# A change to a kernel

A Trainium2 kernel in raw Bass. Each change is traced through the code before it is run; then its result is given, and at the end why.

## The inputs

From the reference program:

~~~python
D_MODEL = 1024
BATCH = 1
SEQ = 512
DEPTH = 1
D_MIX = D_MODEL
D_ATTN = D_MIX // 2
D_LRU = D_MIX - D_ATTN
HEAD_DIM = 64
N_ATTN_HEADS = D_ATTN // HEAD_DIM
N_LRU_BLOCKS = 8
LRU_BLOCK = D_LRU // N_LRU_BLOCKS
CONV_WIDTH = 4
LRU_C = 8.0
Q_BLOCK = 128
N_GROUPS = 4
EXPERTS_PER_GROUP = 4
N_EXPERTS = N_GROUPS * EXPERTS_PER_GROUP
TOP_K_IN_GROUP = 2
D_EXPERT = D_MODEL // 2
LN_EPS = 1e-5
RMS_EPS = 1e-6
NEG_INF = -1e30
DEEPNORM_ALPHA = (2.0 * DEPTH) ** 0.25
DEEPNORM_BETA = (8.0 * DEPTH) ** -0.25
D_IN = 3 * D_ATTN + N_ATTN_HEADS + 2 * D_LRU
_first_inputs = first_inputs
_narrow_inputs = first_inputs
GRID_W = 64
CTX_LEN = 256
NA_HEADS = 8
NA_WIN_R = 8
NA_WIN_C = 16
GQA_HEADS = 8
GQA_KV_HEADS = 2
ROPE_THETA = 10000.0
N_EXPERTS_2 = 32
TOP_K = 4
D_FF = D_MODEL
SWIGLU_LIMIT = 7.0
SWIGLU_ALPHA = 1.702
EXPERT_BLOCK = 128
NORM_EPS = 1e-6
NA_WIDTH = NA_HEADS * HEAD_DIM
GQA_WIDTH = GQA_HEADS * HEAD_DIM
GQA_KV_WIDTH = GQA_KV_HEADS * HEAD_DIM
def setup_inputs(seed=0):
    out = dict(first_inputs(seed))
    for name, value in second_inputs(seed + 1).items():
        if name != "x":
            out[name + "_2"] = value
    return out
def setup_inputs(seed=0):
    import zlib
    import numpy as np
    out = dict(_drawn_inputs(seed))
    spreads = {}
    factors = {'ctx_2': 6.953,
     'c_ctx_2': 2.818,
     'b_mod_2': 8.0,
     'g_pre_mix_2': 8.0,
     'g_post_mix_2': 8.0,
     'g_pre_ffn_2': 8.0,
     'g_post_ffn_2': 28.038,
     'rpb_2': 51.382,
     'g_qnorm_2': 8.0,
     'g_knorm_2': 8.0,
     'b_router_2': 47.466,
     'b_gu_2': 43.319,
     'b_dn_2': 64.0}
    for name, (base, spread) in spreads.items():
        noise = np.random.default_rng([zlib.crc32(name.encode()), seed]).standard_normal(out[name].shape)
        drawn = base * np.exp(spread * noise) if base else spread * noise
        out[name] = __import__('jax').numpy.asarray(drawn.astype(out[name].dtype))
    for name, factor in factors.items():
        out[name] = (out[name] * factor).astype(out[name].dtype)
    return out
~~~

## The kernel

This version passes the check below. Parts that the changes do not touch are left out, as marked.

~~~python
from collections import namedtuple
from contextlib import ExitStack, contextmanager
import concourse.bass as bass
from concourse import mybir
F32 = mybir.dt.float32
F32R = mybir.dt.float32r
I32 = mybir.dt.int32
U32 = mybir.dt.uint32
ALU = mybir.AluOpType
ACT = mybir.ActivationFunctionType
AX = mybir.AxisListType
P = 128
D = 1024
KD = D // P
T = 512
TT = T // P
# ... lines 17 to 21 left out
ALPHA = 2.0 ** 0.25
NEG = -1e30
SLOTS = 6
HI_SLOTS = 3
AHEAD = 2
CHUNK = 2048
# ... lines 28 to 33 stand in the diff
    return eng.matmul(out, a[1], b[0], start=False, stop=stop)
def chain(eng, sem):
    count = [0]
    def link(ins):
        count[0] += 1
        ins.then_inc(sem, 1)
        eng.wait_ge(sem, count[0])
# ... lines 41 to 43 left out
    before = nc.snapshot_sems()
# ... lines 45 to 50 left out
def sems(nc, ctx, prefix, *names):
    return namedtuple("Semaphores", names)(*[nc.alloc_semaphore(name=f"{prefix}_{n}") for n in names])
def stream_sems(nc, ctx, prefix, k, used=None, after=None, offset=0, more_hi=(), slots=SLOTS):
    s = Parts()
    s.hi_made = nc.alloc_semaphore(name=f"{prefix}_hi_made")
    s.lo_made = nc.alloc_semaphore(name=f"{prefix}_lo_made")
    s.chunk_used = used if used is not None else nc.alloc_semaphore(name=(f"{prefix}_chunk_used"))
    s.after, s.offset, s.ahead, s.ahead_landed = after, offset, 0, ()
# ... lines 59 to 61 left out
    s.landed = [nc.alloc_semaphore(name=(f"{prefix}_landed{i}")) for i in range(slots)]
# ... lines 63 to 65 left out
def load_chunk(sp, k, s, src, c, per=0, j=0):
    slots = len(s.raw)
    if per or c >= slots:
        sp.wait_ge(s.chunk_used, used_by(s, c - slots, per, j))
# ... lines 70 to 72 left out
    sp.dma_start(dst, src).then_inc(s.landed[c % slots], 16)
def load_ahead(nc, k, block, name, srcs):
    if not srcs:
        return
    here = nc.alloc_semaphore(name=f"{name}_ahead")
# ... lines 78 to 82 left out
def landed(eng, s, c, per=0, j=0):
    slots = len(s.raw)
# ... lines 85 to 90 left out
    eng.wait_ge(s.landed[c % slots], (per // slots) * 16 * j + 16 * (c // slots + 1))
def make_hi(act, k, s, c, per=0, j=0, whole=False):
    landed(act, s, c, per, j)
    if whole:
        act.wait_ge(s.hi_made, per * j + c)
        act.sem_inc(s.hi_made, 1)
# ... lines 97 to 100 left out
def make_lo(dve, k, s, c, per=0, j=0, whole=False):
    dve.wait_ge(s.hi_made, per * j + c + 1)
    if whole:
        dve.wait_ge(s.lo_made, per * j + c)
        dve.sem_inc(s.lo_made, 1)
# ... lines 106 to 108 left out
def chunk_halves(pe, k, s, c, width, per=0, j=0):
# ... lines 110 to 116 left out
    rows = [("conv_w", a["conv_w"].rearrange("o w (j p) -> (o w j) p", p=P)),
            ("conv_b", a["conv_b"].rearrange("o (j p) -> (o j) p", p=P)),
            ("b_rg", a["b_rg"].rearrange("o (j p) -> (o j) p", p=P)),
            ("b_ig", a["b_ig"].rearrange("o (j p) -> (o j) p", p=P)),
            ("lam", a["lru_lambda"].rearrange("o (j p) -> (o j) p", p=P)),
            ("g_lru", a["g_lru"].rearrange("o (j p) -> (o j) p", p=P)),
# ... lines 123 to 139 left out
class Modulation:
    def __init__(self, nc, name, jobs, acc, pairs, slots, early):
        self.jobs, self.acc, self.pairs, self.slots = jobs, acc, pairs, slots
        self.s = sems(nc, None, name, "acc", "summed", "reduced", "chain", "put", "rows_turned", "rows_made")
        self.landed = [nc.alloc_semaphore(name=f"{name}_landed{i}") for i in range(len(slots))]
# ... lines 145 to 148 left out
        self.place = [c % len(slots) if c < first else early + (c - first) % (len(slots) - early) for c in range(total)]
    def use(self, c):
        return self.place[:c].count(self.place[c])
    def ready(self, u):
        return [i for i in range(len(self.jobs)) if u >= 0 and u * MOD_PER <= KD * i + KD - 1 < (u + 1) * MOD_PER]
    def load(self, pool, c):
        slot, n = self.place[c], self.use(c)
        if n:
            pool.wait_ge(self.s.acc, [b for b in range(c) if self.place[b] == slot][-1] + 1)
        _, w, _, piece = self.jobs[c // KD][0:4]
        src = w[0, c % KD * P:(c % KD + 1) * P, piece * D:(piece + 1) * D]
        pool.dma_start(self.slots[slot], src).then_inc(self.landed[slot], 16)
    def accumulate(self, k, dve, u):
        for c in range(u * MOD_PER, min((u + 1) * MOD_PER, len(self.place))):
            i, kd = c // KD, c % KD
            acc, chunk, cond = self.acc[i % NACC], self.slots[self.place[c]], self.jobs[i][0]
            scale = k.silu[:, KD * cond + kd:KD * cond + kd + 1]
            dve.wait_ge(self.landed[self.place[c]], 16 * (self.use(c) + 1))
# ... lines 167 to 183 left out
    def put(self, k, dve, jobs):
        for i in jobs:
            _, _, block, piece, kind, target, gain, _ = self.jobs[i]
            at = block * NBIAS + piece * KD
            bias, total = k.bias_cols[:, at:at + KD], k.small[:, 96 + KD * (i % 2):96 + KD * (i % 2) + KD]
            pair = k.psum[:, self.pairs[i % 2]:self.pairs[i % 2] + 2, :].rearrange("p b (m n) -> p (b m) n", n=P)
            dve.wait_ge(self.s.summed, i + 1)
            dve.tensor_reduce(total, pair, AX.X, ALU.add).then_inc(self.s.reduced, 1)
            dve.wait_ge(self.s.reduced, i + 1)
            if kind == "plain":
                dve.tensor_tensor(target, total, bias, ALU.add).then_inc(self.s.put, 1)
                continue
            ins = dve.scalar_tensor_tensor(out=target, in0=total, scalar=1.0, in1=bias, op0=ALU.add, op1=ALU.add)
            if kind == "gain":
                ins.then_inc(self.s.chain, 1)
                dve.wait_ge(self.s.chain, sum(job[4] == "gain" for job in self.jobs[:i + 1]))
# ... lines 200 to 205 left out
    def copy_rows(self, k, act):
        n = len(self.jobs)
        act.wait_ge(self.s.rows_turned, 1)
        act.activation(k.arena[0:n * KD, ROWS_AT:ROWS_AT + P], k.psum[0:n * KD, 6, 0:P], ACT.Copy).then_inc(self.s.rows_made, 1)
    def store_rows(self, k, sp):
        sp.wait_ge(self.s.rows_made, 1)
        for i, job in enumerate(self.jobs):
            k.mod_stores += 1
            sp.dma_start(job[7].rearrange("o (k p) -> (o k) p", p=P),
                         k.arena[i * KD:(i + 1) * KD, ROWS_AT:ROWS_AT + P]).then_inc(k.mod_stored, 16)
ZEROS_AT = 24596
def first_in(nc, k, a, xn, u, chunks, whole, ada, acc, later, held):
    rows, nrows = column_rows(a)
    outs = [(n, use, i) for n, ch in enumerate(chunks) for use in ch["uses"]
            for i in range(TT if use["kind"] == "T" else 2)]
    after = [sum(o[0] <= n for o in outs) for n in range(len(chunks))]
# ... lines 222 to 230 left out
    PAIRS, TURN = (2, 4), (6, 7, 2, 3, 4, 5, 6, 7)
    with stage(nc) as ctx:
# ... lines 233 to 370 left out
        def _(act):
# ... lines 372 to 381 left out
            for i in range(KD):
# ... lines 383 to 385 left out
                act.activation(whole[i % 2], k.psum[:, TURN[i], :], ACT.Identity, bias=k.mod["sh1"][:, i:i + 1],
                               scale=k.mod["sc1"][:, i:i + 1]).then_inc(s.whole, 1)
# ... lines 388 to 403 left out
        def _(dve):
            link = chain(dve, s.chain)
            def accumulate(i, kd):
                c, kk = NQ * i + kd // 2, kd % 2
                chunk = ada[c].rearrange("p (k n) -> p k n", k=2)[:, kk, :]
                scale = k.silu[:, kd:kd + 1]
# ... lines 410 to 419 left out
            def put(i, name, extra):
                pair = k.psum[:, PAIRS[i]:PAIRS[i] + 2, :].rearrange("p b (m n) -> p (b m) n", n=P)
# ... lines 422 to 474 left out
def normalise(nc, k, name, src, ntt, width, dst, centre, eps, gain=None, bias=None, store=None, gate=None):
    halves = width // 512
    with stage(nc) as ctx:
        s = sems(nc, ctx, name, "rows", "chain", "ready", "root", "done", "stored")
# ... lines 479 to 549 left out
def column_chunk(w, first, width=256):
# ... lines 551 to 747 left out
def attend(nc, k, name, spec, probs, turned, make, first=(), ahead=()):
# ... lines 749 to 774 left out
    logits = k.psum[:, 0:4, :].rearrange("p (b a) n -> p b (a n)", b=2)
    with stage(nc) as ctx:
# ... lines 777 to 887 left out
        def _(dve):
# ... lines 889 to 891 left out
            def find_max(u):
                h, t = u // TILES, u % TILES
                dve.wait_ge(s.scored, u + 1)
                if spec.bias is not None:
                    part, bias = spec.bias(logits[:, u % 2, :], h, t)
# ... lines 897 to 907 left out
            def scale(u):
# ... lines 909 to 945 left out
    spec.splits, spec.bias, spec.late = False, None, {}
# ... lines 947 to 958 left out
        rows = slice(HD * (h % 2), HD * (h % 2) + HD)
# ... lines 960 to 1049 left out
def block_one_mixer(nc, k, a):
    w_1, w_2 = a["w_ada"], a["w_mod_2"]
    g_ffn = col(k, "g_ffn", 0, KD)
    mod, gate = k.mod, k.gate_rows
# ... lines 1054 to 1059 left out
    arena = k.arena
    def beside_in(nc):
        acc = [k.rows[:, 0, :], k.rows[:, 1, :], k.pair[:].rearrange("p a n -> p (a n)"), arena[:, 23060:23060 + D]]
        slots = [arena[:, c:c + D] for c in (16384, 17408, 0, 1024, 2048, 3072)]
# ... lines 1064 to 1110 left out
    branches.whole = [x[:, j, :] for x in (o, lru) for j in range(4)]
# ... lines 1112 to 1115 left out
    branches.columns = (k.mod_turned, k.mod_columns.rearrange("c (j p) -> (c j) p", p=P))
    spare = k.ring[:, 0:2, :].rearrange("p a (b n) -> p (a b) n", n=D)
    u = k.ring[:, 2:4, :].rearrange("p a (b n) -> p (a b) n", n=T)
    rows = [k.rows[:, 0, :]] + [k.ring[:, 4 + i // 2, D * (i % 2):D * (i % 2) + D] for i in range(4)]
# ... lines 1120 to 1133 left out
def project_and_normalise(nc, k, name, first, mixed, weights, tmp, upper, lower, last, rows, routers, xn, u):
    W = sum(ws.shape[1] for ws, _ in routers)
    router, bias = router_weights(k, W), router_bias(k, W)
# ... lines 1137 to 1144 left out
    with stage(nc) as ctx:
        s = sems(nc, ctx, name, "rows", "router", "last", "w_hi", "w_lo", "multiplied", "emptied", "chain", "squared1", "inverted1",
                 "rooted1", "mixed", "squared2", "inverted2", "rooted2", "done", "turned", "put", "scored", "stored", "m_hi", "m_lo", "b_squared", "b_summed",
                 "meant1", "meant2", "columns", "summed", "b_inverted", "b_rooted", "half", "part")
# ... lines 1149 to 1240 left out
        def _(act):
            def square(t, src, out, total, done):
                act.activation(out, src, ACT.Square, accum_out=total[:, t:t + 1]).then_inc(done, 1)
            def root(t, inv, out, ready, done):
# ... lines 1245 to 1250 left out
            def branch_in(t):
# ... lines 1252 to 1254 left out
                act.activation(tmp[:, t % 2, :], x_rows(k.psum[:, 0:2, :]), ACT.Copy,
                               scale=branch_root[:, 2 * t:2 * t + 1]).then_inc(s.part, 1)
            def spread(t, meant, minus, out, total, done):
                act.wait_ge(meant, t + 1)
# ... lines 1259 to 1276 left out
            if first:
                for kk in range(KD):
                    if kk % 2 == 0:
                        act.activation(hi[kk // 2], raw[kk // 2], ACT.Copy).then_inc(s.w_hi, 1)
                    act.activation(mixed[0][kk], first.whole[kk], ACT.Copy, scale=first.gain[kk]).then_inc(s.m_hi, 1)
                for part, squares in zip(first.parts, first.squares):
                    act.activation(squares, part, ACT.Square).then_inc(s.b_squared, 1)
# ... lines 1284 to 1331 left out
        def _(dve):
            link = chain(dve, s.chain)
            def invert(t, src, scale, eps, inv, ready):
                link(dve.tensor_scalar(inv[:, t:t + 1], src, scale, eps, ALU.mult, ALU.add))
                dve.reciprocal(inv[:, t:t + 1], inv[:, t:t + 1]).then_inc(ready, 1)
            def mean(t, total, minus, meant):
                dve.tensor_scalar(minus[:, t:t + 1], total[:, t:t + 1], -1.0 / D, None, ALU.mult).then_inc(meant, 1)
# ... lines 1339 to 1344 left out
            def mix_in(t):
                x, part = k.x[:, t, :], tmp[:, t % 2, :]
                if first:
                    gate = rows[0][0]
# ... lines 1349 to 1381 left out
            def take_out(t):
                x, out, scale, shift = k.x[:, t, :], xn[:, t, :], rows[3 - (not first)][0], rows[4 - (not first)][0]
# ... lines 1384 to 1433 left out
def route(nc, k, name, experts, top, groups, m):
    E, G = experts, groups
    W = E + G
    R = k.route
    NI = R.max_items + 1
# ... lines 1439 to 1448 stand in the diff
            for x in shape:
                n *= x
            ap = k.arena[:, ROUTE_AT + at[0]:ROUTE_AT + at[0] + n]
            at[0] += n
            if len(shape) == 1:
                return ap
            letters = "abcd"[:len(shape)]
            return ap.rearrange(f"p ({' '.join(letters)}) -> p {' '.join(letters)}",
                                **{x: y for x, y in zip(letters, shape)})
        bias, logits = router_bias(k, W), take(TT, W)
        scores, cand = take(TT, E), take(TT, E)
        best, first, chosen = take(TT, top), take(TT), take(top, TT, E)
        total, shifted, picked = take(TT), take(TT, top), take(TT + 1, E)
        below = take(P)
# ... lines 1463 to 1482 stand in the diff
                for half in range(2):
                    sp.dma_start(k.rows[32 * half:32 * half + m.experts].rearrange("p a d -> p (a d)"), b_up
                                 ).then_inc(R.bias_landed, 16)
            sp.wait_ge(s.items, 1)
# ... lines 1487 to 1499 stand in the diff
                for r in range(1, top):
# ... lines 1501 to 1506 stand in the diff
            pe.matmul(k.psum[:, 1, 0:(TT + 1) * E], k.before[:], picked.rearrange("p t e -> p (t e)"), start=True, stop=False)
            for t in range(TT):
                ins = pe.matmul(k.psum[:, 1, (t + 1) * E:(TT + 1) * E], k.ones[:], wide(picked[:, t, :], 1, TT - t),
                                start=False, stop=t == TT - 1)
# ... lines 1511 to 1517 stand in the diff
        def _(act):
            if G:
                act.wait_ge(s.gexp_in, 1)
# ... lines 1521 to 1524 left out
        def _(dve):
            link = chain(dve, s.chain)
# ... lines 1527 to 1538 left out
            dve.sem_inc(s.logits, 1)
# ... lines 1540 to 1565 left out
            dve.sem_inc(s.chosen, 1)
            dve.tensor_tensor(shifted, best, wide(best[:, :, 0], 2, top), ALU.subtract).then_inc(s.wexp_in, 1)
# ... lines 1568 to 1573 left out
            dve.sem_inc(s.weighed, 1)
            dve.wait_ge(s.ranked, 1)
# ... lines 1576 to 1584 left out
            link(dve.tensor_reduce(R.expert_f[:, 0:NI], cmp, AX.X, ALU.add))
            link(dve.tensor_scalar(R.expert_f[:, 0:NI], R.expert_f[:, 0:NI], E - 1.0, None, ALU.min))
            link(dve.tensor_copy(R.expert_i[:, 0:NI], R.expert_f[:, 0:NI]))
            dve.sem_inc(s.items, 1)
# ... lines 1589 to 1592 left out
            for r in range(top):
                link(dve.tensor_tensor(cand, chosen[:, r], pos, ALU.mult))
                link(dve.tensor_reduce(posf[:, :, r], cand, AX.X, ALU.add))
            link(dve.tensor_copy(pos_i.bitcast(I32), posf))
# ... lines 1597 to 1622 stand in the diff
    w, first = part
    rows = w[bass.ds(e, 1)].rearrange(m.row_view, p=P)
    per = CHUNK // m.width
# ... lines 1626 to 1632 stand in the diff
    KPC = CHUNK // m.width
    BANKS = m.width // 512
    nA = nC = KD // KPC
# ... lines 1636 to 1642 stand in the diff
        at[0] += n
        return (k.arena_r if rounded else k.arena)[0:rows, at[0] - n:at[0]]
    def tiles(n, rounded=False):
        return take(n * P, rounded).rearrange("p (k n) -> p k n", k=n)
    xg = take(D)
    xw = [tiles(KD) for _ in range(2)] if WHOLE else None
    x_hi, x_lo = [tiles(KD, True) for _ in range(2)], [tiles(KD, True) for _ in range(2)]
    h = take(m.width)
    gate, sig, prod = (take(m.width) for _ in range(3))
    h_hi, h_lo = tiles(FK, True), tiles(FK, True)
    ysb = take(D).rearrange("p (h n) -> p h n", h=2)
    idx, to_row = take(1).bitcast(I32), take(1).bitcast(I32)
# ... lines 1655 to 1668 left out
    with stage(nc) as ctx:
        s = sems(nc, ctx, name, "idx", "to_row", "settled", "gathered", "x_turned", "x_whole", "x_hi", "x_lo", "part_read",
# ... lines 1671 to 1676 left out
        PAIRS = (R.max_items - 1) // 2
        @block.sync
        def _(sp):
            def up(e, part, c0, per, j):
# ... lines 1681 to 1683 left out
            def down(e, c0, per, j):
# ... lines 1685 to 1693 left out
            if biased:
                for t in range(TT):
                    sp.wait_ge(s.y_made, t + 1)
                    sp.dma_start(m.y[t * P:(t + 1) * P, :], first_y[t]).then_inc(R.y_ready, 16)
            with sp.Fori(0, PAIRS) as i:
                for p in (1, 2):
                    j = 2 * i + p
                    with sp.If(j < n):
                        e = expert(j)
                        up(e, m.gate, -nB, PER, j)
                        down(expert(j - 1), nA - nB, PER, j)
                        up(e, m.up, nA, PER, j)
            down(expert(n - 1), -nB, PER, n)
            then.sync(sp)
        @block.gpsimd
        def _(pool):
            n = pool.value_load(R.last[0:1, 0:1], min_val=0, max_val=R.max_items - 1) + 1
            def gather(j, first=False):
                if not first:
                    pool.wait_ge(s.gathered, 16 * j)
                pool.tensor_copy(idx, R.ids[:, bass.ds(j, 1)]).then_inc(s.idx, 1)
                pool.wait_ge(s.idx, j + 1)
# ... lines 1716 to 1737 stand in the diff
                    with pool.If(j < n):
                        gather(j + 1)
                        scatter(j - 1)
            scatter(n - 1)
            pool.wait_ge(s.y_stored, 16 * n + 16)
            pool.sem_inc(s.finished, 1)
        @block.tensor
        def _(pe):
            n = pe.value_load(R.last[0:1, 0:1], min_val=0, max_val=R.max_items - 1) + 1
            def turn_x(j, first=False):
                pe.wait_ge(s.gathered, 16 * j + 16)
# ... lines 1749 to 1762 left out
            def up(p, half, c0, per, j, before=None):
# ... lines 1764 to 1785 left out
            def down(j, c0, per, jj):
                pe.wait_ge(s.h_lo, jj)
                for q in range(nB):
                    w = chunk_halves(pe, k, ss, c0 + q, D, per, jj)
                    if q == 0:
                        pe.wait_ge(s.y_put, j + 1)
# ... lines 1792 to 1820 left out
            pe.wait_ge(s.gathered, 32)
# ... lines 1822 to 1842 left out
        def _(act):
# ... lines 1844 to 1853 left out
            def sigmoid(j, free=True):
                if m.swiglu:
# ... lines 1856 to 1858 left out
                    act.activation(sig, gate, ACT.Sigmoid, scale=1.702).then_inc(s.sig, 1)
# ... lines 1860 to 1864 left out
                act.wait_ge(s.h_turned, j + 1)
                part, banks = turned_banks(h_hi, FK)
                act.activation(part, banks, ACT.Copy).then_inc(s.h_hi, 1)
# ... lines 1868 to 1874 stand in the diff
            make_hi(act, k, ss, 0)
            if biased:
                for t in range(TT):
# ... lines 1878 to 1882 left out
            for c in range(nA + nC):
                if c >= 2:
                    make_hi(act, k, ss, c, whole=c in WHOLE)
                if c == nA - 1:
                    read_x(1, 1)
                if c == nA + 1:
                    if not m.swiglu:
                        act.wait_ge(ss.chunk_used, FIRST + nA)
                    sigmoid(0, False)
            with act.Fori(0, PAIRS) as i:
                for p in (1, 2):
                    j = 2 * i + p
                    with act.If(j < n):
                        for l in range(PER):
# ... lines 1897 to 1900 left out
                            if l == nA + 2:
                                if not m.swiglu:
                                    act.wait_ge(ss.chunk_used, PER * j + (FIRST - nB + nA))
                                sigmoid(j)
                        act.wait_ge(ss.chunk_used, PER * j + (FIRST + nA))
# ... lines 1906 to 1915 left out
        def _(dve):
            n = dve.value_load(R.last[0:1, 0:1], min_val=0, max_val=R.max_items - 1) + 1
            def select(dst, j, sem):
                dve.tensor_scalar(dst[0:64, :], wide(k.half_row[:, 0], 1, P), R.expert_f[0:64, bass.ds(j, 1)], None,
                                  ALU.is_equal).then_inc(sem, 1)
# ... lines 1921 to 1930 left out
            def clip_gate(j, used):
                dve.wait_ge(ss.chunk_used, used + FIRST)
                dve.tensor_scalar(gate, up_banks(0), 7.0, None, ALU.min).then_inc(s.part_read, 1)
            def glu_gate(j):
                dve.wait_ge(s.sig, j + 1)
                dve.tensor_tensor(gate, gate, sig, ALU.mult).then_inc(s.scaled, 1)
# ... lines 1937 to 1946 left out
            def silu_up(j, used):
# ... lines 1948 to 1951 left out
                dve.sem_inc(s.h_part, 1)
            dve.sem_inc(ss.chunk_used, FIRST)
# ... lines 1954 to 1980 left out
            if biased:
                dve.wait_ge(R.y_ready, 16 * TT)
            with dve.Fori(0, PAIRS) as i:
                for p in (1, 2):
                    j = 2 * i + p
                    with dve.If(j < n):
# ... lines 1987 to 2003 left out
                        if biased:
                            select(sel_up[(p + 1) % 2], j + 1, s.sel_up)
                        lo_x(j + 1, (p + 1) % 2)
            if m.swiglu:
# ... lines 2008 to 2011 left out
            lo_h(n - 1)
            for q in range(1, nB):
                make_lo(dve, k, ss, -nB + q, PER, n)
# ... lines 2015 to 2032 stand in the diff
        sp.wait_ge(finished, 1)
        rows_of(0)
        rows_of(1)
        rows_of(2)
        rows_of(3)
        for i, src in enumerate(ahead):
# ... lines 2039 to 2044 stand in the diff
        def square(t):
            act.wait_ge(s.normed, t + 1)
            act.activation(xn[:, t, :], k.x[:, t, :], ACT.Square, accum_out=squares[:, t:t + 1]).then_inc(s.squared, 1)
        def apply(t):
            act.wait_ge(s.ready2, t + 1)
            act.activation(rstd2[:, t:t + 1], inv2[:, t:t + 1], ACT.Sqrt).then_inc(s.root2, 1)
            act.wait_ge(s.root2, t + 1)
# ... lines 2052 to 2062 stand in the diff
        square(1)
        apply(0)
        spread(3)
        root(2)
        square(2)
        apply(1)
        root(3)
        square(3)
        apply(2)
        apply(3)
# ... lines 2073 to 2084 stand in the diff
            x = k.x[:, t, :]
            dve.wait_ge(s.spread, t + 1)
            link(dve.tensor_scalar(inv[:, t:t + 1], spreads[:, t:t + 1], 1.0 / D, 1e-5, ALU.mult, ALU.add))
            dve.reciprocal(inv[:, t:t + 1], inv[:, t:t + 1]).then_inc(s.ready, 1)
            if t == 0:
                dve.wait_ge(s.affine, 32)
            link(dve.scalar_tensor_tensor(out=x, in0=x, scalar=minus[:, t:t + 1], in1=gain, op0=ALU.add, op1=ALU.mult))
            dve.wait_ge(s.root, t + 1)
            dve.scalar_tensor_tensor(out=x, in0=x, scalar=rstd[:, t:t + 1], in1=bias, op0=ALU.mult,
                                     op1=ALU.add).then_inc(s.normed, 1)
        def mean(t):
            dve.wait_ge(s.squared, t + 1)
# ... lines 2097 to 2113 left out
def combine_and_store(nc, k, y, gain_dram, gate_dram, out, finished):
    R = k.route
    total = k.arena[:, 4096:4096 + TT * D].rearrange("p (t d) -> p t d", t=TT)
    squared = k.arena[:, 8192:8192 + TT * D].rearrange("p (t d) -> p t d", t=TT)
    gain, gate = k.rows[:, 0, :], k.rows[:, 1, :]
    inv, rstd, squares = (k.small[:, 4 * i:4 * i + TT] for i in range(3))
    s = sems(nc, None, "cs", "rows", "chain", "squared", "ready", "root", "done", "stored")
    landed_y = [nc.alloc_semaphore(name=f"cs_y{i}") for i in range(TT)]
    HALF = D // 2
    def sync(sp):
        sp.dma_start(gain, gain_dram.partition_broadcast(P)).then_inc(s.rows, 16)
        sp.dma_start(gate, gate_dram.partition_broadcast(P)).then_inc(s.rows, 16)
        sp.wait_ge(finished, 1)
        for t in range(TT):
            sp.dma_start(total[:, t, :], y[t * P:(t + 1) * P, :]).then_inc(landed_y[t], 16)
# ... lines 2129 to 2134 left out
    def scalar(act):
        def square(t):
            act.wait_ge(landed_y[t], 16)
            act.activation(squared[:, t, :], total[:, t, :], ACT.Square, accum_out=squares[:, t:t + 1]).then_inc(s.squared, 1)
        def root(t):
            act.wait_ge(s.ready, t + 1)
            act.activation(rstd[:, t:t + 1], inv[:, t:t + 1], ACT.Sqrt).then_inc(s.root, 1)
# ... lines 2142 to 2149 left out
    def vector(dve):
        link = chain(dve, s.chain)
        def mean(t):
            dve.wait_ge(s.squared, t + 1)
            link(dve.tensor_scalar(inv[:, t:t + 1], squares[:, t:t + 1], 1.0 / D, 1e-6, ALU.mult, ALU.add))
            dve.reciprocal(inv[:, t:t + 1], inv[:, t:t + 1]).then_inc(s.ready, 1)
        def apply(t):
            dve.wait_ge(s.root, t + 1)
# ... lines 2158 to 2163 left out
        link(dve.tensor_tensor(gain, gain, gate, ALU.mult))
# ... lines 2165 to 2171 left out
        apply(3)
    then = Parts()
    then.sync, then.scalar, then.vector = sync, scalar, vector
# ... lines 2175 to 2181 stand in the diff
    xn = k.arena[:, 0:TT * D].rearrange("p (t d) -> p t d", t=TT)
    experts(nc, k, "e1", m, lambda nc, finished: combine_and_normalise(
        nc, k, a, k.y_dram, k.gate_rows[1:2, :], xn, [column_chunk(a["w_in_2"][0], c) for c in IN2_FIRST], finished))
# ... lines 2185 to 2209 left out
def bias_table(nc, k, table, copies):
    flat, mask = bias_rows_of(k)
    rows = flat.rearrange("p (m c) -> p m c", c=48)
# ... lines 2213 to 2218 left out
    with stage(nc) as ctx:
        s = sems(nc, ctx, "rpb", "flip", "rounded", "multiplied", "put")
# ... lines 2221 to 2253 left out
def second_in(nc, k, a, xn, u, uc, ctx_x, ctx_n, chunks, qb, kb, tables, ahead):
# ... lines 2255 to 2260 left out
    after = [sum(o[0] <= n for o in outs) for n in range(len(chunks))]
# ... lines 2262 to 2271 left out
    whole, ctx_whole = k.pair, k.pair
# ... lines 2273 to 2275 left out
    with stage(nc) as ctx:
        s = sems(nc, ctx, "in2", "multiplied", "emptied", "turned", "whole", "u_hi", "u_lo", "ctx_loaded", "ctx_ready",
                 "ctx_root", "ctx_done", "ctx_turned", "ctx_whole", "ctx_hi", "ctx_lo", "rot_loaded", "q_mean", "q_root",
                 "k_mean", "k_root", "rotated", "bias_loaded", "chain", "chain_act")
        stored = [nc.alloc_semaphore(name=f"in2_stored{i}") for i in range(4)]
        ss = stream_sems(nc, ctx, "in2", k, used=s.multiplied, after=after, slots=4)
# ... lines 2282 to 2301 left out
        def _(pe):
            def turn_x(i):
                if i >= 2:
                    pe.wait_ge(s.whole, i - 1)
# ... lines 2306 to 2354 left out
        def _(act):
            def put_x(i):
# ... lines 2357 to 2360 left out
                act.activation(out, psum, ACT.Identity, bias=k.mod["sh1_2"][:, i:i + 1],
                               scale=k.mod["sc1_2"][:, i:i + 1]).then_inc(s.whole, 1)
                act.wait_ge(s.whole, i + 1)
                act.activation(u[0][:, i, :], whole[:, i % 2, :], ACT.Copy).then_inc(s.u_hi, 1)
            def put_ctx(bank):
# ... lines 2366 to 2368 left out
                for i in range(2):
                    kk = 2 * bank + i
                    act.activation(ctx_whole[:, bank % 2, i * CTX:(i + 1) * CTX], k.psum[:, 4 + bank, i * CTX:(i + 1) * CTX],
                                   ACT.Identity, bias=k.mod["shc"][:, kk:kk + 1],
                                   scale=k.mod["scc"][:, kk:kk + 1]).then_inc(s.ctx_whole, 1)
# ... lines 2374 to 2501 left out
def neighbour_attention(nc, k, a, qa, ka, va, oat):
# ... lines 2503 to 2527 left out
    def bias(logits, h, t):
# ... lines 2529 to 2540 left out
        rows = slice(HD * (h % 2), HD * (h % 2) + HD)
        return oat[0][rows, h // 2, :], oat[1][rows, h // 2, :], rows
    spec.products, spec.bias, spec.mix, spec.out = products, bias, mix, out
# ... lines 2544 to 2605 left out
def grouped_attention(nc, k, a, qr, kr, kvb, obt):
# ... lines 2607 to 2616 left out
    spec.bias = None
    def asked(h):
        dst, rows = queries[:, h % 2, :], slice(HD, P)
# ... lines 2620 to 2632 left out
        rows = slice(HD * (h % 2), HD * (h % 2) + HD)
# ... lines 2634 to 2645 left out
    def make(nc, ctx):
        s = sems(nc, ctx, "gqp", "v_hi", "v_lo")
# ... lines 2648 to 2664 left out
def merge(nc, k, branches, gate_b, fourth, zt, following):
# ... lines 2666 to 2668 left out
    with stage(nc) as ctx:
        s = sems(nc, ctx, "mg", "gate_b", "w_hi", "w_lo", "multiplied", "emptied", "second", "z", "z_hi", "next_hi")
        next_landed = [nc.alloc_semaphore(name=f"mg_next{i}") for i in range(3)]
# ... lines 2672 to 2693 left out
        def _(act):
            def z_hi(f):
                act.wait_ge(s.z, f + 1)
                out, whole = from_grid(zt[0][:, f, :], gates[0][:, f, :])
                act.activation(out, whole, ACT.Copy).then_inc(s.z_hi, 1)
# ... lines 2699 to 2713 left out
        def _(dve):
# ... lines 2715 to 2720 left out
            def gate(c, i):
# ... lines 2722 to 2727 left out
            def z_lo(f):
                dve.wait_ge(s.z_hi, f + 1)
                out, whole = from_grid(zt[1][:, f, :], gates[0][:, f, :])
# ... lines 2731 to 2755 left out
def block_two_mixer(nc, k, a):
# ... lines 2757 to 2766 left out
    def use_f(dst, j0, first, uu, tokens, scale=1.0):
# ... lines 2768 to 2812 left out
    rows = [k.arena[:, 20480 + D * i:20480 + D * (i + 1)] for i in range(4)]
    weights = ([k.hi_ring[:, i, :] for i in range(HI_SLOTS)] + [fourth], [k.ring_lo[:, i, :] for i in range(4)],
               [k.ring[:, i, :] for i in range(4)])
    mixed = [[x[:, kk, :] for kk in range(KD)] for x in zt]
    project_and_normalise(nc, k, "out2", None, mixed, weights, area(12288, 2, D), 2, 2, following[3],
                          list(zip(rows, (a["g_post_mix_2"][0], k.gate_rows[2], k.gate_rows[7], k.gate_rows[6]))),
                          [(a["w_router_2"][0], a["b_router_2"][0])], area(0, TT, D), area(16384, KD, T))
# ... lines 2820 to 2826 stand in the diff
    experts(nc, k, "e2", m, lambda nc, finished: combine_and_store(
        nc, k, k.y_dram, a["g_post_ffn_2"][0], k.gate_rows[3], out[0], finished))
def program(nc, a, out):
    with ExitStack() as ctx:
        def sb(name, shape, dtype=F32):
            return ctx.enter_context(nc.sbuf_tensor("sb_" + name, shape, dtype))
# ... lines 2833 to 2839 left out
        k.ident, k.ones, k.before, k.causal = (sb(n, [P, P]) for n in ("ident", "ones", "before", "causal"))
        k.neg_sel = sb("neg_sel", [P, NH, P])
        k.iota, k.token, k.half_row = sb("iota", [P, P]), sb("token", [P, TT]), sb("half_row", [64, 1])
        k.rows = sb("rows", [P, 2, D])
        k.pair = sb("pair", [P, 2, 512])
# ... lines 2845 to 2853 left out
        k.arena, k.arena_r = sb_twice("arena", [P, ARENA])
        k.psum = ctx.enter_context(nc.psum_tensor("psum_all", [P, 8, 512], F32))
        k.route = Parts()
        k.route.expert_i, k.route.expert_f = sb("expert_i", [P, 48], I32), sb("expert_f", [P, 48])
        k.route.ids, k.route.dest = sb("ids", [P, 48], I32), sb("dest", [P, 48], I32)
        k.route.last, k.route.weight = sb("last", [P, 1], I32), sb("weight", [P, TT, 4])
        k.route.share, k.comb = sb("share", [P, 48]), sb("comb", [P, TT, 32])
        k.branch_gates = nc.dram_tensor("branch_gates", (2, D, T), F32).ap()
        k.rpb_pad = nc.dram_tensor("rpb_pad", (RPB_SIZE,), F32).ap()
# ... lines 2863 to 2870 stand in the diff
        block_one_moe(nc, k, a)
        block_two_mixer(nc, k, a)
        block_two_moe(nc, k, a, out)
_INS = ["x", "c", "w_ada", "b_ada", "w_in", "b_f", "conv_w", "conv_b", "w_rg", "b_rg", "w_ig", "b_ig", "lru_lambda",
        "g_attn", "g_lru", "w_out", "ln1_g", "ln1_b", "w_grp", "b_grp", "w_exp", "b_exp", "w_e_gate", "w_e_up",
        "w_e_down", "ln2_g", "ln2_b", "c_2", "ctx_2", "c_ctx_2", "w_mod_2", "b_mod_2", "g_pre_mix_2",
        "g_post_mix_2", "g_pre_ffn_2", "g_post_ffn_2", "w_in_2", "rpb_2", "g_qnorm_2", "g_knorm_2", "w_out_a_2",
        "w_out_b_2", "w_o_2", "w_router_2", "b_router_2", "w_gu_2", "b_gu_2", "w_dn_2", "b_dn_2"]
# ... lines 2879 to 2894 left out
~~~

## The check

Each version is built for the chip and then run in the instruction-level simulator with its race detector on. The run must end, and the outputs must be finite and agree with the reference within bounds. A version can fail by a data race, a semaphore race, a deadlock, NaN or inf, wrong values, a read of memory that it has not written, or a refusal by the build. The simulator fills memory that was never written with NaN and refuses most reads of bytes that still belong to an earlier tile.

## Change 1, to the kernel above

~~~diff
--- before.py
+++ after.py
@@ -28,6 +28,7 @@
 ARENA = 24832
 ROWS_AT = 24700
 ROUTE_AT = 8192
+SKIP = 4096
 def split3(eng, out, a, b, start, stop):
     eng.matmul(out, a[0], b[0], start=start, stop=False)
     eng.matmul(out, a[0], b[1], start=False, stop=False)
@@ -1439,10 +1440,11 @@
     R.ahead_landed = [nc.alloc_semaphore(name=f"{name}_ahead{i}") for i in range(chunks_ahead(m))]
     R.y_ready = nc.alloc_semaphore(name=f"{name}_y_ready")
     R.bias_landed = nc.alloc_semaphore(name=f"{name}_bias_landed")
+    biased = m.bias is not None
+    columns = 2 * NI if biased else NI
     with stage(nc) as ctx:
         s = sems(nc, ctx, name, "chain", "gexp_in", "gexp", "wexp_in", "wexp", "chosen",
-                 "ranked", "slots", "listed", "items", "zeroed", "logits", "weighed", "comb")
-        zero = k.arena[:, 0:D]
+                 "ranked", "slots", "listed", "items", "logits", "weighed", "comb", "placed", "slot_hot")
         at = [0]
         def take(*shape):
             n = 1
@@ -1463,20 +1465,16 @@
         counts, blocks, upto, start = take(E), take(E), take(E), take(E)
         pos, posf, cmp = take(TT, E), take(TT, top), take(NI, E)
         pos_i, slot_i, item_i, slot_f, item_f = (take(TT, top) for _ in range(5))
-        place, dest, empty = take(TT), take(NI), take(NI)
+        place, dest, empty = take(TT, top), take(NI), take(NI)
+        slot_hot, item_hot = take(TT * top, P), take(TT * top, columns)
         shares = [take(TT, E) for _ in range(top)]
-        slot_hot, item_hot = take(TT * top, P), take(TT * top, 2 * NI)
         if G:
             g_cand, g_hot, g_best, g_shift, g_total = (
                 take(TT, G), take(TT, G), take(TT), take(TT, G), take(TT))
         block = ctx.enter_context(nc.Block())
         @block.sync
         def _(sp):
-            if m.bias is None:
-                sp.wait_ge(s.zeroed, 1)
-                for t in range(TT):
-                    sp.dma_start(m.y[t * P:(t + 1) * P, :], zero).then_inc(R.y_ready, 16)
-            else:
+            if biased:
                 b_up, b_down = m.bias
                 sp.dma_start(k.pair[0:m.experts].rearrange("p a d -> p (a d)"), b_down).then_inc(R.bias_landed, 16)
                 sp.wait_ge(s.logits, 1)
@@ -1487,13 +1485,10 @@
             e = sp.value_load(R.expert_i[0:1, 0:1], min_val=0, max_val=E - 1)
             for c, src in enumerate(first_chunks(m, e)):
                 sp.dma_start(k.ring[:, c, :].rearrange("p (a b) -> p a b", a=src.shape[1]), src).then_inc(R.ahead_landed[c], 16)
-            if m.bias is None:
-                sp.wait_ge(R.y_ready, 16 * TT)
         @block.gpsimd
         def _(pool):
-            if m.bias is None:
-                pool.memset(zero, 0.0).then_inc(s.zeroed, 1)
-            else:
+            pool.memset(k.arena[:, 0:D], 0.0)
+            if biased:
                 pool.wait_ge(s.weighed, 1)
                 for r in range(top):
                     pool.tensor_tensor(shares[r], chosen[:, r], wide(R.weight[:, :, r], 2, E), ALU.mult).then_inc(s.comb, 1)
@@ -1501,6 +1496,11 @@
                     pool.wait_ge(s.comb, top + r - 1)
                     pool.tensor_tensor(k.comb[:] if r == top - 1 else shares[0], shares[0], shares[r],
                                        ALU.add).then_inc(s.comb, 1)
+            pool.wait_ge(s.placed, 1)
+            for t in range(TT):
+                for r in range(top):
+                    pool.tensor_scalar(slot_hot[:, t * top + r, :], k.iota[:], slot_f[:, t, r:r + 1], None,
+                                       ALU.is_equal).then_inc(s.slot_hot, 1)
         @block.tensor
         def _(pe):
             pe.wait_ge(s.chosen, 1)
@@ -1511,7 +1511,8 @@
             ins.then_inc(s.ranked, 1)
             for i in range(TT * top):
                 pe.wait_ge(s.slots, i + 1)
-                ins = pe.matmul(k.psum[:, 3, 0:2 * NI], slot_hot[:, i, :], item_hot[:, i, :], start=i == 0,
+                pe.wait_ge(s.slot_hot, i + 1)
+                ins = pe.matmul(k.psum[:, 3, 0:columns], slot_hot[:, i, :], item_hot[:, i, :], start=i == 0,
                                 stop=i == TT * top - 1)
             ins.then_inc(s.listed, 1)
         @block.scalar
@@ -1597,26 +1598,32 @@
             link(dve.tensor_scalar(slot_i.bitcast(I32), pos_i.bitcast(I32), P - 1, None, ALU.bitwise_and))
             link(dve.tensor_scalar(item_i.bitcast(I32), pos_i.bitcast(I32), 7, None, ALU.logical_shift_right))
             link(dve.tensor_copy(slot_f, slot_i.bitcast(I32)))
+            dve.sem_inc(s.placed, 1)
             link(dve.tensor_copy(item_f, item_i.bitcast(I32)))
-            link(dve.tensor_scalar(place, k.token[:], 1.0, None, ALU.add))
+            for r in range(top):
+                ins = dve.tensor_scalar(place[:, :, r], k.token[:], 1.0 + (0 if biased else r * T), None, ALU.add)
+            link(ins)
             for t in range(TT):
                 for r in range(top):
                     pair = t * top + r
-                    dve.tensor_scalar(slot_hot[:, pair, :], k.iota[:], slot_f[:, t, r:r + 1], None, ALU.is_equal)
-                    dve.tensor_scalar(item_hot[:, pair, 0:NI], k.iota[:, 0:NI], item_f[:, t, r:r + 1],
-                                      place[:, t:t + 1], ALU.is_equal, ALU.mult)
-                    dve.tensor_scalar(item_hot[:, pair, NI:2 * NI], k.iota[:, 0:NI], item_f[:, t, r:r + 1],
-                                      R.weight[:, t, r:r + 1], ALU.is_equal, ALU.mult).then_inc(s.slots, 1)
+                    ins = dve.tensor_scalar(item_hot[:, pair, 0:NI], k.iota[:, 0:NI], item_f[:, t, r:r + 1],
+                                            place[:, t, r:r + 1], ALU.is_equal, ALU.mult)
+                    if biased:
+                        ins = dve.tensor_scalar(item_hot[:, pair, NI:2 * NI], k.iota[:, 0:NI], item_f[:, t, r:r + 1],
+                                                R.weight[:, t, r:r + 1], ALU.is_equal, ALU.mult)
+                    ins.then_inc(s.slots, 1)
             dve.wait_ge(s.listed, 1)
             listed = k.psum[:, 3, 0:NI]
-            link(dve.tensor_scalar(dest, listed, 0.0, None, ALU.is_equal))
+            link(dve.tensor_scalar(dest, listed, 0.0, 1.0 if biased else float(SKIP), ALU.is_equal, ALU.mult))
             link(dve.tensor_scalar(dest, dest, k.token[:, 0:1], None, ALU.mult))
             link(dve.tensor_tensor(dest, dest, listed, ALU.add))
-            link(dve.tensor_scalar(empty, listed, 0.0, float(T + 1), ALU.is_equal, ALU.mult))
+            link(dve.tensor_scalar(empty, listed, 0.0, T + 1.0 if biased else 1.0, ALU.is_equal, ALU.mult))
             link(dve.scalar_tensor_tensor(out=dest, in0=dest, scalar=-1.0, in1=empty, op0=ALU.add, op1=ALU.add))
             link(dve.tensor_copy(R.dest[:, 0:NI], dest))
-            link(dve.tensor_scalar(R.ids[:, 0:NI], R.dest[:, 0:NI], T - 1, None, ALU.bitwise_and))
-            link(dve.tensor_copy(R.share[:, 0:NI], k.psum[:, 3, NI:2 * NI]))
+            link(dve.tensor_scalar(R.ids[:, 0:NI], R.dest[:, 0:NI], SKIP * P - SKIP + 2 * T - 1 if biased else SKIP * P - SKIP + T - 1,
+                                   None, ALU.bitwise_and))
+            if biased:
+                link(dve.tensor_copy(R.share[:, 0:NI], k.psum[:, 3, NI:2 * NI]))
 def chunks_ahead(m):
     return min(SLOTS, 2 * KD * m.width // CHUNK)
 def up_chunks(m, e, part):
@@ -1626,7 +1633,7 @@
     return [rows[:, i * per:(i + 1) * per, first:first + m.width] for i in range(KD // per)]
 def first_chunks(m, e):
     return (up_chunks(m, e, m.gate) + up_chunks(m, e, m.up))[0:chunks_ahead(m)]
-Experts = namedtuple("Experts", "width experts gate up down row_view bias down_bias swiglu whole x y")
+Experts = namedtuple("Experts", "width experts top gate up down row_view bias down_bias swiglu whole x y")
 def experts(nc, k, name, m, ending):
     R = k.route
     FK = m.width // P
@@ -1636,7 +1643,7 @@
     nB = FK // 2
     PER = nA + nB + nC
     WHOLE = m.whole
-    HT_BEFORE = nA - 1
+    HT_BEFORE = max(1, nA - 2)
     biased = m.bias is not None
     at = [0]
     def take(n, rounded=False, rows=P):
@@ -1716,22 +1723,26 @@
                 if not first:
                     pool.wait_ge(s.x_turned, j)
                 pool.sem_inc(s.settled, 1)
-                pool.indirect_dma_start(xg, None, m.x, bass.IndirectOffsetOnAxis(ap=idx.bitcast(U32), axis=0)
-                                        ).then_inc(s.gathered, 16)
+                pool.indirect_dma_start(xg, None, m.x, bass.IndirectOffsetOnAxis(ap=idx.bitcast(U32), axis=0),
+                                        bounds_check=T if biased else T - 1, oob_is_err=False).then_inc(s.gathered, 16)
             def scatter(j):
                 pool.wait_ge(s.y_stored, 16 * j + 16)
                 pool.tensor_copy(to_row, R.dest[:, bass.ds(j, 1)]).then_inc(s.to_row, 1)
                 pool.wait_ge(s.to_row, j + 1)
                 pool.wait_ge(s.y_put, j + 2)
                 pool.sem_inc(s.settled, 1)
-                pool.indirect_dma_start(m.y, bass.IndirectOffsetOnAxis(ap=to_row.bitcast(U32), axis=0),
-                                        ysb.rearrange("p h n -> p (h n)"), None, compute_op=ALU.add
-                                        ).then_inc(s.y_stored, 16)
+                rows, place = ysb.rearrange("p h n -> p (h n)"), bass.IndirectOffsetOnAxis(ap=to_row.bitcast(U32), axis=0)
+                if biased:
+                    pool.indirect_dma_start(m.y, place, rows, None, compute_op=ALU.add).then_inc(s.y_stored, 16)
+                else:
+                    pool.indirect_dma_start(m.y, place, rows, None, bounds_check=m.top * T - 1,
+                                            oob_is_err=False).then_inc(s.y_stored, 16)
             pool.sem_inc(s.y_put, 1)
-            pool.dma_start(m.y[T + P:T + 2 * P, 0:TT], k.token[:]).then_inc(s.y_stored, 16)
+            pool.dma_start(m.y[4 * T:4 * T + P, 0:TT], k.token[:]).then_inc(s.y_stored, 16)
             gather(0, True)
             gather(1)
-            pool.wait_ge(R.y_ready, 16 * TT)
+            if biased:
+                pool.wait_ge(R.y_ready, 16 * TT)
             with pool.Fori(0, PAIRS) as i:
                 for p in (1, 2):
                     j = 2 * i + p
@@ -1868,7 +1879,7 @@
             def put_y(j):
                 act.wait_ge(s.y_stored, 16 * j + 16)
                 act.activation(ysb.rearrange("p h n -> p (h n)"), k.psum[:, YB:YB + 2, :].rearrange("p b n -> p (b n)"),
-                               ACT.Copy, scale=R.share[:, bass.ds(j, 1)]).then_inc(s.y_put, 1)
+                               ACT.Copy, scale=R.share[:, bass.ds(j, 1)] if biased else 1.0).then_inc(s.y_put, 1)
             if biased:
                 act.wait_ge(s.comb_turned, 1)
                 act.activation(comb_t, k.psum[0:m.experts, YB, :], ACT.Copy).then_inc(s.comb_read, 1)
@@ -2015,18 +2026,19 @@
             then.vector(dve)
 def combine_and_normalise(nc, k, a, y, gate_dram, xn, ahead, finished):
     R = k.route
-    got = k.arena[:, 4096:4096 + TT * D].rearrange("p (m d) -> p m d", d=D)
+    got = k.arena[:, 4096:4096 + 2 * TT * D].rearrange("p (m d) -> p m d", d=D)
     gate, gain, bias = k.rows[:, 0, :], k.rows[:, 1, :], k.pair.rearrange("p a n -> p (a n)")
     at = k.small
     sums, minus, spreads = (at[:, 4 * i:4 * i + TT] for i in range(3))
     inv, rstd, squares = at[:, 80:84], at[:, 84:88], at[:, 88:92]
     inv2, rstd2 = at[:, 92:96], at[:, 96:100]
-    s = sems(nc, None, "cx", "gate", "affine", "weights", "chain", "meant", "spread", "ready", "root", "normed", "squared",
+    s = sems(nc, None, "cx", "gate", "affine", "weights", "weighted", "chain", "meant", "spread", "ready", "root", "normed", "squared",
              "ready2", "root2")
-    landed_y = [nc.alloc_semaphore(name=f"cx_y{i}") for i in range(TT)]
+    landed_y = [nc.alloc_semaphore(name=f"cx_y{i}") for i in range(2 * TT)]
     def sync(sp):
         def rows_of(t):
-            sp.dma_start(got[:, t, :], y[t * P:(t + 1) * P, :]).then_inc(landed_y[t], 16)
+            for r in range(2):
+                sp.dma_start(got[:, 2 * t + r, :], y[r * T + t * P:r * T + (t + 1) * P, :]).then_inc(landed_y[2 * t + r], 16)
         sp.dma_start(gate, gate_dram[0].partition_broadcast(P)).then_inc(s.gate, 16)
         sp.dma_start(gain, a["ln2_g"][0].partition_broadcast(P)).then_inc(s.affine, 16)
         sp.dma_start(bias, a["ln2_b"][0].partition_broadcast(P)).then_inc(s.affine, 16)
@@ -2039,6 +2051,9 @@
             sp.dma_start(k.ring[:, i, :].rearrange("p (a b) -> p a b", a=src.shape[1]), src).then_inc(s.weights, 16)
         sp.wait_ge(s.weights, 16 * len(ahead))
     def scalar(act):
+        def weigh(t):
+            act.wait_ge(landed_y[2 * t], 16)
+            act.activation(got[:, 2 * t, :], got[:, 2 * t, :], ACT.Copy, scale=R.weight[:, t, 0:1]).then_inc(s.weighted, 1)
         def root(t):
             act.wait_ge(s.ready, t + 1)
             act.activation(rstd[:, t:t + 1], inv[:, t:t + 1], ACT.Sqrt).then_inc(s.root, 1)
@@ -2052,11 +2067,15 @@
             act.activation(xn[:, t, :], k.x[:, t, :], ACT.Copy, scale=rstd2[:, t:t + 1])
         def spread(t):
             act.wait_ge(s.meant, t + 1)
-            act.activation(got[:, t, :], k.x[:, t, :], ACT.Square, bias=minus[:, t:t + 1],
+            act.activation(got[:, 2 * t, :], k.x[:, t, :], ACT.Square, bias=minus[:, t:t + 1],
                            accum_out=spreads[:, t:t + 1]).then_inc(s.spread, 1)
+        weigh(0)
+        weigh(1)
         spread(0)
+        weigh(2)
         spread(1)
         root(0)
+        weigh(3)
         square(0)
         spread(2)
         root(1)
@@ -2073,12 +2092,15 @@
     def vector(dve):
         link = chain(dve, s.chain)
         def add(t):
-            x, mine = k.x[:, t, :], got[:, t, :]
-            dve.wait_ge(landed_y[t], 16)
+            x, mine, other = k.x[:, t, :], got[:, 2 * t, :], got[:, 2 * t + 1, :]
+            dve.wait_ge(s.weighted, t + 1)
+            dve.wait_ge(landed_y[2 * t + 1], 16)
+            link(dve.scalar_tensor_tensor(out=other, in0=other, scalar=R.weight[:, t, 1:2], in1=mine,
+                                          op0=ALU.mult, op1=ALU.add))
             if t == 0:
                 dve.wait_ge(s.gate, 16)
-            link(dve.tensor_tensor(mine, mine, gate, ALU.mult))
-            link(dve.scalar_tensor_tensor(out=x, in0=x, scalar=ALPHA, in1=mine, op0=ALU.mult, op1=ALU.add,
+            link(dve.tensor_tensor(other, other, gate, ALU.mult))
+            link(dve.scalar_tensor_tensor(out=x, in0=x, scalar=ALPHA, in1=other, op0=ALU.mult, op1=ALU.add,
                                           accum_out=sums[:, t:t + 1]))
             dve.tensor_scalar(minus[:, t:t + 1], sums[:, t:t + 1], -1.0 / D, None, ALU.mult).then_inc(s.meant, 1)
         def affine(t):
@@ -2175,7 +2197,7 @@
     return then
 def block_one_moe(nc, k, a):
     k.route.max_items = 23
-    m = Experts(width=512, experts=16, gate=(a["w_e_gate"][0], 0), up=(a["w_e_up"][0], 0), down=a["w_e_down"][0],
+    m = Experts(width=512, experts=16, top=2, gate=(a["w_e_gate"][0], 0), up=(a["w_e_up"][0], 0), down=a["w_e_down"][0],
                 row_view="a (k p) n -> p (a k) n", bias=None, down_bias=None, swiglu=False, whole=(),
                 x=k.xn_dram, y=k.y_dram)
     route(nc, k, "r1", 16, 2, 4, m)
@@ -2820,7 +2842,7 @@
 def block_two_moe(nc, k, a, out):
     k.route.max_items = 47
     w_gu = a["w_gu_2"][0]
-    m = Experts(width=1024, experts=32, gate=(w_gu, 0), up=(w_gu, 1024), down=a["w_dn_2"][0],
+    m = Experts(width=1024, experts=32, top=4, gate=(w_gu, 0), up=(w_gu, 1024), down=a["w_dn_2"][0],
                 row_view="a (k p) n -> p (a k) n", bias=[a["b_gu_2"][0], a["b_dn_2"][0]], down_bias=2048, swiglu=True,
                 whole=(), x=k.xn_dram, y=k.y_dram)
     route(nc, k, "r2", 32, 4, 0, m)
@@ -2863,8 +2885,8 @@
         k.rpb_rows = nc.dram_tensor("rpb_rows", (P, NH * GRID_H * 48), F32).ap()
         k.mod_stored, k.mod_stores = nc.alloc_semaphore(name="mod_stored"), 0
         k.rpb_rows_made = nc.alloc_semaphore(name="rpb_rows_made")
-        k.xn_dram = nc.dram_tensor("xn_dram", (T, D), F32).ap()
-        k.y_dram = nc.dram_tensor("y_dram", (T + 2 * P, D), F32).ap()
+        k.xn_dram = nc.dram_tensor("xn_dram", (T + 1, D), F32).ap()
+        k.y_dram = nc.dram_tensor("y_dram", (4 * T + P, D), F32).ap()
         k.gate_rows = nc.dram_tensor("gate_rows", (8, D), F32).ap()
         k.mod_columns = nc.dram_tensor("mod_columns", (2, CHUNK), F32).ap()
         block_one_mixer(nc, k, a)
~~~

### Trace

**Step 1. The hunks.**
- `SKIP = 4096` is new.
- `route`: `biased` and `columns` are added, `zeroed` is dropped, and `placed` and `slot_hot` are added. `place` becomes (TT, top), and `item_hot` gets `columns` columns.
- Sync in `route`: the zero stores to `m.y` and their wait go.
- Pool: an unconditional `memset(k.arena[:, 0:D], 0.0)`. It also takes over `slot_hot`.
- PE: one more wait, and PSUM bank 3 gets `columns` columns.
- DVE: new `place`, `dest`, `empty` and `ids` arithmetic. `R.share` is written only if biased.
- `Experts` gains `top`. `HT_BEFORE` becomes `max(1, nA - 2)`.
- Gather and scatter get bounds. The unbiased scatter is a plain write, and the token store moves to row 4T.
- `put_y` scale changes.
- `combine_and_normalise` reads two rows per token and weighs them.
- `xn_dram` has T+1 rows and `y_dram` has 4T+P.

**Step 2. One-hots in `route`.** Does Pool read `slot_f` too early? `link(dve.tensor_copy(slot_f, ...))` waits for completion, then `dve.sem_inc(s.placed, 1)`, and Pool has `pool.wait_ge(s.placed, 1)`. PE multiplies pair i after `s.slots >= i+1` and `s.slot_hot >= i+1`. Block one has 8 pairs and block two has 16, and both producers increment once per pair. The `place` writes for r = 0..top-2 carry no increment, but the last is linked and VectorE is a strict FIFO. Both pointer scalars are fp32. SBUF operands on Pool are legal. Ordered.

**Step 3. Numbers, unbiased.** NI is 24. A filled slot has listed = token + 1 + 512r, so dest = token + 512r, in 0..1023. An empty slot at partition p gives 4096p + 0 - 1 + 1 = 4096p, at most 520192, exact in fp32. The scatter bound is 2·512-1 = 1023, so p >= 1 is skipped. Would p = 0 overwrite row 0? Each expert's items fill from slot 0, so a real item j < n has slot 0 filled. Item n is gathered but not scattered. The mask 4096·127 + 511 turns 512r + token into token and keeps 4096p, which the gather bound 511 skips. Partition 0 of item n gives id 0, a written row.

**Step 4. Skipped gather rows.** What does `xg` hold in them? `xg = take(D)` starts at arena column 0, which is exactly the range of the memset. Route scratch starts at 8192. Pool's later `slot_hot` completions follow the memset on each core, so the bytes are zero before the first gather. Later trips leave a finite older row. Unbiased items stay finite, and their extra rows are not stored.

**Step 5. Rows of y, block one.** Are all 1024 rows written? Each token has one row per r, and each (t, r) pair is listed once. `combine` reads `y[r*T + t*P : ...]` after `finished`, which Pool increments after `s.y_stored` is 16n+16. Consecutive scatters are separated by `pool.wait_ge(s.y_stored, 16 * j + 16)`. The removed zeroing is no longer needed, and its `y_ready` waits went with it. The token store at rows 2048..2175 fits 2176 rows.

**Step 6. Combine.** `got` now covers 4096..12288. At width 512 the printed experts allocations are 1024+2048+2048+512+1536+1024+1024+2, about 9218 columns, all consumed before `finished`. ACT issues weigh(0), weigh(1), spread(0). `add(0)` waits `weighted >= 1` and `landed_y[1]`. spread(t) overwrites `got[:, 2t]` after `meant`, which comes after the linked read of `mine`. weigh(2) precedes spread(1), and weigh(3) follows root(0). DVE's call order is left out. A natural order add 0, add 1, affine 0, add 2 does not block. `R.weight` persists from `route`.

**Step 7. `HT_BEFORE`.** Width 512: nA = 2, and the value stays 1. Width 1024: nA = 4, and the value goes from 3 to 2. Its uses are left out, so whether h is made before PE needs it cannot be settled here. No failure is shown.

**Step 8. Numbers, biased.** NI is 48. An empty slot gives p + 0 - 1 + 513 = 512 + p, the dump rows of the accumulate, inside `y_dram`. The mask is 4096·127 + 1023, so ids = 512 + p for an empty slot, where the old mask 511 gave p, a written row. The bound is `T if biased`, that is 512. Partitions p >= 1 are skipped. Partition 0 with id 512 is in bounds, and it reads row 512 of `xn_dram`.

**Step 9. Who writes row 512?** The tensor was (T, D) and becomes (T+1, D). No hunk adds a store to the new row, and the previous stores filled 512 rows. So row 512 is never written. When is that id used? Only for an item whose slot 0 is empty, which is item n. Pool runs `if j < n: gather(j + 1)`, and at j = n-1 this gathers item n. The read therefore happens on every schedule, with n at most 47 and column n inside the 48.

**Step 10. Does the bad row go anywhere?** DVE runs `lo_x(j + 1, (p + 1) % 2)` for j = n-1, so item n is also turned and split. PE's `turn_x` waits on `s.gathered` and transposes `xg` with the identity. A NaN in partition 0 reaches PSUM, and ACT and DVE read it there. The results for item n are neither multiplied by weights nor stored, so the final output would be untouched. The NaN arises inside the run only.

**Step 11. Would the run tolerate it?** The earlier kernel accumulated block one's empty slots onto rows 512 + p of `y_dram`, which no printed line wrote before. That suggests a DMA touching such DRAM may go unreported. There, however, no compute engine read the result, while here PE, ACT and DVE do. The Trainium skill does not say. The check names NaN on the way as a failure.

**Step 12. Weighing.** Routing, bounds, plain scatter and combining hold together. The one certain defect is the gather of row 512 for item n in block two. Its NaN would first be met by PE in the transpose. The unseen use of `HT_BEFORE` is a lesser risk. The forecast is a failure by NaN on the way, with a substantial chance that the simulator ignores it because no output depends on it.

Verdict before the run: it produces NaN or inf (chance of passing: 47 in 100).

### Result

The version produced NaN or inf.

~~~text
NonfiniteError: xn_dram has 1024 nan elements, 100% of the runs that the gather moves
~~~

## Trying a fix

Steps 8 and 9 found this fault. The message's 1024 nan elements are one row of D = 1024: row 512 of `xn_dram`, gathered by partition 0 of item n in block two. Partition 0 needs a written row, while the other empty slots stay skipped.

~~~diff
--- before.py
+++ after.py
@@ -1624,4 +1624,5 @@
                                    None, ALU.bitwise_and))
             if biased:
+                link(dve.tensor_scalar(R.ids[0:1, 0:NI], R.ids[0:1, 0:NI], T - 1, None, ALU.bitwise_and))
                 link(dve.tensor_copy(R.share[:, 0:NI], k.psum[:, 3, NI:2 * NI]))
 def chunks_ahead(m):
~~~

On partition 0 the mask 511 turns id 512 into 0 and leaves tokens 0 to 511 alone, so item n gathers one written row, as it does in block one. Ids 513 to 639 stay above the bound, and `R.dest` is untouched. The new instruction is linked, so it adds no unordered access. The remaining risk is an older fault that the NaN hid, such as a race or the left-out uses of `HT_BEFORE`. Chance of passing: 78 in 100.

The patched version passed the check.

The run confirms that partition 0's id was the fault: masked again with `T - 1`, it passes the simulator's check; the patched version was not run on a chip. The patch cures the fault and keeps the skipping of the other empty slots. It leaves `bounds_check=T if biased else T - 1` and the row added by `(T + 1, D)`, which no id selects now; both could go back. That tidying was not tested.

## Why change 1 failed

The rule comes from the message: every row that the gather moves must be finite, even when its result is dropped. Before the change the old mask `T - 1` turned an empty slot's 512 + p into p, a written row.

On a chip the read of row 512 would stay inside the tensor, and no printed line gives that row a value. By the printed lines item n is never scattered, so likely only the checker objects (not run on a chip).

The trace in hindsight. Steps 8 and 9 decided it. Step 11's "may go unreported", drawn from the accumulate, does not carry over to the gather: the gather's read was reported. Step 12 is false in "first be met by PE in the transpose": the check stopped at the gather, before any engine reads `xg`. Step 10's way of the NaN through PE rests on left-out lines of `turn_x` and was not needed. Step 7 and the DVE order in step 6 also rest on left-out lines. For a gather, the result settles the doubt whether the simulator ignores a NaN that no output uses. The patched version keeps the new `HT_BEFORE` value and passes, so that value did not fail this check.

To carry over. When a change to index masks or bounds changes the rows that padding slots of an indirect gather select, work out which of their ids stay within the bound, including partition 0 of an all-empty item, and find who writes each such row, even if its result is discarded.
